# A change to a kernel

A Trainium2 kernel in raw Bass. Each change is traced through the code before it is run; then its result is given, and at the end why.

## The inputs

From the reference program:

~~~python
D_MODEL = 1024
BATCH = 1
SEQ = 256
DEPTH = 2
DEC_BATCH = 8
DEC_SEQ = 8
PAST_LEN = 1024
PAGE_SIZE = 128
HEAD_DIM = 64
N_MIX_HEADS = D_MODEL // HEAD_DIM
A_HEADS = 6
B_HEADS = 5
C_HEADS = N_MIX_HEADS - A_HEADS - B_HEADS
C_DK = 64
C_DV = HEAD_DIM
D_MIX = (A_HEADS + B_HEADS) * HEAD_DIM + C_HEADS * C_DV
D_FF = 2816
MOBA_BLOCK = 256
MOBA_TOPK = 3
MOBA_Q_BLOCK = 16
FOX_Q_BLOCK = 128
HGRN_CHUNK = 64
ROPE_THETA = 10000.0
FOX_BIAS_INIT = 2.0
EPS = 1e-6
NEG_BIG = -1e30
IN_SPLIT_SIZES = (A_HEADS * HEAD_DIM,) * 3 + (B_HEADS * HEAD_DIM,) * 3 + (B_HEADS,) + (C_HEADS * C_DK, C_HEADS * C_DK, C_HEADS * C_DV, C_HEADS * C_DV)
D_IN = sum(IN_SPLIT_SIZES)
kernel_name = 'hymba_moba_fox_hgrn2_macaron_step'
~~~

The reference program's inputs, by name, type and shape:

~~~text
x_prompt: float32 [1, 256, 1024]
x_sample: float32 [8, 8, 1024]
cache_moba_k: float32 [2, 80, 128, 6, 64]
cache_moba_v: float32 [2, 80, 128, 6, 64]
cache_fox_k: float32 [2, 80, 128, 5, 64]
cache_fox_v: float32 [2, 80, 128, 5, 64]
cache_fox_logf: float32 [2, 80, 128, 5]
state_hgrn: float32 [2, 8, 5, 64, 64]
page_table: int32 [8, 8]
norm_ffn1_g: float32 [2, 1024]
ffn1_w_gate: float32 [2, 1024, 2816]
ffn1_w_up: float32 [2, 1024, 2816]
ffn1_w_down: float32 [2, 2816, 1024]
norm_mix_g: float32 [2, 1024]
w_in: float32 [2, 1024, 3397]
fox_f_bias: float32 [2, 5]
hgrn_lb_logits: float32 [2, 320]
hgrn_norm_g: float32 [2, 64]
w_out: float32 [2, 1024, 1024]
norm_ffn2_g: float32 [2, 1024]
ffn2_w_gate: float32 [2, 1024, 2816]
ffn2_w_up: float32 [2, 1024, 2816]
ffn2_w_down: float32 [2, 2816, 1024]
norm_final_g: float32 [1024]
~~~

## The kernel

This version passes the check below. Parts that the changes do not touch are left out, as marked.

~~~python
import itertools
from contextlib import ExitStack
import numpy as np
import concourse.bass as bass
from concourse import mybir
F32 = mybir.dt.float32
F32R = mybir.dt.float32r
I32 = mybir.dt.int32
U32 = mybir.dt.uint32
ALU = mybir.AluOpType
ACT = mybir.ActivationFunctionType
AX = mybir.AxisListType
ds = bass.ds
D, SEQ, DEPTH, DB, DS = 1024, 256, 2, 8, 8
PAST, PAGE = 1024, 128
HD, AH, BH, CH = 64, 6, 5, 5
FF = 2816
NS = DB * DS
NT = SEQ + NS
KT_D = D // 128
FT = FF // 128
NPG = PAST // PAGE
NPOOL = DB * NPG * 5 // 4
BLK = 256
NBLK = PAST // BLK
EPS, NEG = 1e-6, -1e30
SCALE = HD ** -0.5
AW, BW = AH * HD, BH * HD
# ... lines 29 to 39 left out
T = {_n: _j for _j, _n in zip((0, 3, 6, 9, 12, 13, 16, 19, 22, 25, 28), ("qa", "qf", "ka", "kf", "ff", "qc", "fc", "gc", "va", "vf", "ic"))}
def _whole(n, *js):
    return [((_col[n] + 128 * j,), (T[n] + j,)) for j in js]
def _shared(low, high, at=256):
# ... lines 44 to 53 left out
Y_FIRST, Y_ROWS = (0, 128, NT - 128), (slice(0, 128), slice(0, 128), slice(128 - NS, 128))
# ... lines 55 to 117 left out
    for e, (g, at) in enumerate(((0, 0), (0, 8), (1, 0), (1, 8), (0, 16))):
# ... lines 119 to 127 left out
BLOCKS = DB * NBLK
def ring_units():
    order = []
    for L in range(DEPTH):
        order += [(L, "keys", 0, u) for u in range(3)]
        for i in range(BLOCKS):
            q, n = divmod(i, NBLK)
            if i + 1 < BLOCKS:
                order += [(L, "keys", i + 1, u) for u in range(3)]
            if q >= 1:
                order += {0: [], 1: [(L, "weights", q - 1, u) for u in range(3)], 2: [(L, "values", q - 1)], 3: [(L, "out", q - 1)]}[n]
            if i == LEVEL0:
                order += [(L, "sample", 0)]
            if i == END0:
# ... lines 142 to 153 stand in the diff
RING = 3
# ... lines 155 to 161 stand in the diff
        bank, act = ring_bank(*name), read_by_act(name)
        done[bank, act] = done.get((bank, act), 0) + 1
        reads[name] = done[bank, act]
        previous[name] = last.get(bank)
        last[bank] = name
    return reads, previous
READS, PREVIOUS = ring_reads()
class Chain:
    def __init__(self, eng, sem):
        self.eng, self.sem, self.base, self.n = eng, sem, 0, 0
# ... lines 172 to 176 left out
    def link(self, ins):
        self.mark(ins)
        self.catch_up()
# ... lines 180 to 185 left out
def trunk(nc, a, outs):
    ctx = ExitStack()
    with ctx:
        def sb(name, shape, dt=F32, into=ctx):
            return into.enter_context(nc.sbuf_tensor(name, shape, dt))
        def sem(name):
            return ctx.enter_context(nc.semaphore(name))
# ... lines 193 to 200 left out
        pages = sb("pages", [1, DB * NPG], I32)
# ... lines 202 to 209 left out
        with ExitStack() as r8:
            key_pages = sb("key_pages", [128, 4, 768], F32, r8)
# ... lines 212 to 228 left out
            hh = sb("hh", [128, FT, NT], F32R, r2)
            hl = sb("hl", [128, FT, NT], F32R, r2)
        P = sb("P", [128, 32 * NT + 64])
        pt = lambda n: P[:, n * NT:(n + 1) * NT]
        late_pages = P[:, 0:LATE * (AW + BW)].rearrange("p (n c) -> p n c", n=LATE)
        ROW_AT = [384 * n for n in (0, 2, 1, 3, 4)]
        p3 = lambda n: P[:, n * NT:(n + 3) * NT].rearrange("p (j t) -> p j t", j=3)
# ... lines 236 to 238 left out
        tokf = sb("tokf", [128, 3, BH])
        with ExitStack() as r6:
            oh = sb("oh", [128, 8, NT], F32R, r6)
            ol = sb("ol", [128, 8, NT], F32R, r6)
# ... lines 243 to 250 stand in the diff
        minus_max = sb("minus_max", [ROWS, DB, NBLK + 1])
        masked_max = sb("masked_max", [ROWS, NBLK + 1])
# ... lines 253 to 256 left out
        page_column = b[0][0:DB * NPG, 0:1 + DEPTH].bitcast(I32)
        past_logf = [b[1 + l][0:DB * NPG, 0:PAGE * BH] for l in range(DEPTH)]
        x_rows = [P[:, n * D:(n + 1) * D] for n in range(3)]
# ... lines 260 to 263 left out
        mixed = P[:, T["va"] * NT:(T["va"] + 8) * NT].rearrange("p (j t) -> p j t", j=8)
# ... lines 265 to 269 left out
        out_rows = idle[0:ROWS, 3640:3896]
        scaled = [tokp[0:ROWS, n // 2, 768 * (n % 2):768 * (n % 2) + 256] for n in range(NBLK)]
# ... lines 272 to 278 stand in the diff
        waited = sem("waited")
        small_in = sem("small_in")
# ... lines 281 to 289 left out
        vector_step, scalar_step = sem("vector_step"), sem("scalar_step")
# ... lines 291 to 309 left out
        rec_sigmoids_ready, rec_qk_ready, rec_logf_ready = (sem(n) for n in ("rec_sigmoids_ready", "rec_qk_ready", "rec_logf_ready"))
# ... lines 311 to 317 stand in the diff
        read_act = [sem(f"read_act{j}") for j in range(RING)]
        read_dve = [sem(f"read_dve{j}") for j in range(RING)]
        was_read = lambda *name: ((read_act if read_by_act(name) else read_dve)[ring_bank(*name)], READS[name])
# ... lines 321 to 323 left out
        keys_turned, block_scores_done, block_max_ready, row_max_ready, weights_ready = (
            sem(n) for n in ("keys_turned", "block_scores_done", "block_max_ready", "row_max_ready", "weights_ready"))
        products_cleared, forget_copied = sem("products_cleared"), sem("forget_copied")
        past_in, new_max_ready, new_weights_ready, factors_ready, weights_scaled = (
            sem(n) for n in ("past_in", "new_max_ready", "new_weights_ready", "factors_ready", "weights_scaled"))
# ... lines 329 to 333 left out
        out_hi_ready, out_lo_ready = sem("out_hi_ready"), sem("out_lo_ready")
# ... lines 335 to 341 stand in the diff
        wg = [a["ffn1_w_gate"], a["ffn2_w_gate"]]
# ... lines 343 to 353 left out
        def _(sp):
# ... lines 355 to 386 left out
            sp.dma_start(pages[:, :], a["page_table"].rearrange("(o b) n -> o (b n)", o=1)).then_inc(page_table_in, 16)
            sp.dma_start(K[:, 128:], a["consts"][:, 128:]).then_inc(tables_in, 16)
            sp.wait_ge(page_table_in, 16)
            for L in range(DEPTH):
# ... lines 391 to 394 left out
                for c in range(WIN_CHUNKS):
                    s = c % 2
                    parts, second = [], None
                    for j in range(min(2, WIN_TILES - 2 * c)):
                        cols, _ = TILES[2 * c + j]
                        w = 128 // len(cols)
                        parts.append((raw[s][:, :, 128 * j:128 * j + w], winv[:, ds(L * 8, 8), cols[0]:cols[0] + w]))
                        if len(cols) == 2:
                            second = raw[s][:, :, 128 * j + 64:128 * j + 128], winv[:, ds(L * 8, 8), cols[1]:cols[1] + 64]
                    fill(s, L * USES + OFF["win"] + c // 2, parts)
                    if second is not None:
# ... lines 406 to 426 stand in the diff
                        pv = outs[op].rearrange("l b (n p) h d -> p (l b n) (h d)", p=128)
                        sv = outs[os].rearrange("l b t h d -> l (b t) (h d)")
                        sp.dma_start(pv[:, ds(L * 2, 2), :], tokp[:, 0:2, g * 384:g * 384 + w]).then_inc(stored, 16)
# ... lines 430 to 443 stand in the diff
                store_tokens(KEY_OUTS, out_keys)
                sp.dma_start(outs["fox_logf_prompt"].rearrange("l b (n p) h -> p (l b n) h", p=128)[:, ds(L * 2, 2), :],
                             tokf[:, 0:2, :]).then_inc(out_keys, 16)
# ... lines 447 to 454 stand in the diff
                        if q == 1 and pg % 4 == 3:
                            sp.wait_ge(rows_copied_dve, L * 8 + 6)
                            sp.wait_ge(rows_copied_act, L * 7 + 6)
# ... lines 458 to 476 stand in the diff
                    fill(s, L * USES + USES, [(raw[s][:, :, :], gu_v(w)[:, ds(nl * 8, 8), 0:256])])
            for n in range(3):
# ... lines 479 to 482 left out
                dst = outs["y_prompt"].rearrange("b (n p) d -> (b n) p d", p=128)[n] if n < 2 else \
                    outs["y_sample"].rearrange("b t d -> (b t) d")
                sp.dma_start(dst, P[r0:r0 + rows, n * 1024:(n + 1) * 1024]).then_inc(f_out, 16)
# ... lines 486 to 492 stand in the diff
        def _(pool):
# ... lines 494 to 503 left out
            pool.wait_ge(past_sums_copied, 1)
# ... lines 505 to 517 stand in the diff
                    pool.dma_start(to[:, AW:AW + BW], vfv[:, ds(page + L * NPOOL, 1), :].rearrange("p a c -> p (a c)")).then_inc(landed, 16)
                def load_values(q, first, count):
                    for pg in range(first, first + count):
                        pool.wait_ge(values_used, (L * DB + q) * NPG + pg + 1)
                        load_page(q, pg, value_pages[:, pg, :], v_in[pg])
                def load_late_values(first, count):
# ... lines 524 to 534 stand in the diff
                pool.memset(a_blocks[:, :, :], 0.0).then_inc(products_cleared, 1)
                for i in range(BLOCKS):
                    q, n = divmod(i, NBLK)
                    if 6 <= i + 3 < BLOCKS:
                        add_past(i + 3)
                    if n >= 2 and 1 <= q < DB - 1:
                        load_values(q, 4 * (n - 2), 4)
                    if n < 2 and q == DB - 2:
# ... lines 543 to 548 stand in the diff
            def hi(s, use, nk=8, w=256, halves=0):
                act.wait_ge(raw_in[s], (use + 1) * 32)
# ... lines 551 to 553 left out
                act.activation(whi[s][:, 0:nk, 0:w], raw[s][:, 0:nk, 0:w], ACT.Copy).then_inc(hi_done[s], 1)
# ... lines 555 to 560 left out
            def split_x(w, dst, k):
# ... lines 562 to 565 left out
                act.activation(dst[:, k, :], xt(k), ACT.Copy, scale=gains[:, w * 8 + k:w * 8 + k + 1]).then_inc(xh_ready, 1)
# ... lines 567 to 619 left out
            for L in range(DEPTH):
# ... lines 621 to 623 left out
                def copy_rows(m):
# ... lines 625 to 627 left out
                    act.activation(tok(tt)[0:r, ROW_AT[g]:ROW_AT[g] + 384], PS[0:r, 7, 0:384], ACT.Copy).then_inc(rows_copied_act, 1)
                of = lambda n: b[n][:, :].rearrange("p (j t) -> p j t", j=3)
                done = lambda n: L * (WIN_TILES + 1) + 4 + PROJECTED[n]
                for c in range(2, WIN_CHUNKS):
                    hi(c % 2, L * USES + OFF["win"] + c // 2, 8, 256 if c < WIN_CHUNKS - 1 else 128,
                       L * sum(n % 2 == c % 2 for n in SHARED_CHUNKS) + sum(n % 2 == c % 2 and n <= c for n in SHARED_CHUNKS) if c in SHARED_CHUNKS else 0)
                    if c == 7:
                        act.wait_ge(win_used, done("qf"))
                        act.activation(p3(T["qf"]), p3(T["qf"]), ACT.Copy, scale=SCALE).then_inc(qf_scaled, 1)
                    if c == 9:
                        act.wait_ge(z_ready, L * 2 + 1)
                        act.activation(tmp[2][0:BH, :], tmp[1][0:BH, :], ACT.Exp, scale=-1.0).then_inc(z_exp, 1)
                        act.wait_ge(z_ready, L * 2 + 2)
                        act.activation(tmp[1][0:BH, :], tmp[2][0:BH, :], ACT.Ln).then_inc(z_exp, 1)
# ... lines 642 to 648 left out
                    if c == 12:
# ... lines 650 to 656 left out
                        act.activation(of(2), p3(T["gc"]), ACT.Sigmoid).then_inc(rec_sigmoids_ready, 1)
# ... lines 658 to 666 left out
                def copy_keys(i, u):
                    bank = ring_bank(L, "keys", i, u)
                    act.wait_ge(keys_turned, (L * BLOCKS + i) * 3 + u + 1)
                    if L * BLOCKS + i >= 2:
                        act.wait_ge(block_scores_done, L * BLOCKS + i - 1)
                    act.activation(keys_t[i % 2][:, 4 * u:4 * u + 4, :], PS[:, bank, :].rearrange("p (j c) -> p j c", j=4), ACT.Copy).then_inc(read_act[bank], 1)
# ... lines 673 to 686 left out
                def block_factors(q):
# ... lines 688 to 700 left out
                    for n in range(NBLK):
                        act.activation(scaled[n], weight_rows[:, 256 * n:256 * n + 256], ACT.Copy, scale=factors[:, n:n + 1]).then_inc(weights_scaled, 1)
                    act.activation(new_scaled, new_row_all[:, q, :], ACT.Copy, scale=factors[:, NBLK:NBLK + 1]).then_inc(weights_scaled, 1)
                def copy_weights(q):
# ... lines 705 to 709 left out
                    act.activation(weight_cols[:, 0:4, :], PS[:, bank, 0:4 * ROWS].rearrange("p (g c) -> p g c", g=4), ACT.Copy).then_inc(read_act[bank], 1)
# ... lines 711 to 717 left out
                def copy_probs(n):
# ... lines 719 to 721 left out
                    act.activation(probs_t[n % 2], PS[:, 6, 0:384], ACT.Copy).then_inc(prompt_probs_copied, 1)
# ... lines 723 to 734 left out
                def copy_cross():
                    act.wait_ge(level_products_ready, L * 9 + 9)
                    act.activation(a_cross[:, 0:2, :], PS[:, 5, 0:256].rearrange("p (h t) -> p h t", h=2), ACT.Copy).then_inc(cross_products_copied, 1)
                    act.activation(a_cross[:, 2:5, :], PS[:, 6, 0:384].rearrange("p (h t) -> p h t", h=3), ACT.Copy).then_inc(cross_products_copied, 1)
# ... lines 739 to 741 left out
                def copy_mean_squares():
                    for j in range(3):
                        bank = ring_bank(L, "squares", j)
                        act.wait_ge(rec_mean_squares_ready, L * 3 + j + 1)
                        act.activation(b[3][:, j * NT:(j + 1) * NT], PS[:, bank, 0:NT], ACT.Copy).then_inc(read_act[bank], 1)
                def rec_rstd():
                    for j in range(3):
                        act.wait_ge(*was_read(L, "squares", j))
                    ch.link(act.activation(b[3][:, :], b[3][:, :], ACT.Ln, bias=cst("eps"), scale=1.0 / HD))
                    act.activation(b[3][:, :], b[3][:, :], ACT.Exp, scale=-0.5).then_inc(rec_rstd_ready, 1)
                def prompt_out_hi():
# ... lines 753 to 758 stand in the diff
                    q, n = divmod(i, NBLK)
                    if i == END0 + 5:
                        copy_mean_squares()
                    if i + 1 < BLOCKS:
# ... lines 763 to 791 left out
                act.wait_ge(block_scores_done, (L + 1) * BLOCKS)
# ... lines 793 to 796 left out
                act.activation(oh[:, :, SEQ:NT], mixed[:, :, SEQ:NT], ACT.Copy).then_inc(out_hi_ready, 1)
                for p in range(4):
                    u = L * USES + OFF["wout"] + p
                    hi(0, u + 1, 4 if p < 3 else 8)
                    for k in (2 * p, 2 * p + 1):
# ... lines 802 to 804 left out
                        split_x(L * 3 + 2, xh, k)
                        n = L * KT_D + k
# ... lines 807 to 812 stand in the diff
            act.activation(rstd[:, 0:3], PS[:, 6, 0:3], ACT.Sqrt, bias=cst("eps"), scale=1.0 / D).then_inc(rms_ready, 1)
            act.wait_ge(rstd_ready, DEPTH * 3 + 1)
            for tt in range(3):
                r = Y_ROWS[tt]
                act.wait_ge(y_turned, tt + 1)
                act.activation(P[r, tt * 1024:tt * 1024 + 512], PS[r, tt, :], ACT.Copy, scale=rstd[r, tt:tt + 1]).then_inc(y_copied_act, 1)
        @block.vector
        def _(dve):
# ... lines 821 to 823 left out
            def give(s, n=1):
                dve.sem_inc(s, n)
# ... lines 826 to 838 left out
            def add_square(n):
                dve.wait_ge(squares_ready, n + 1)
                dve.tensor_tensor(sqsum[:, 0:NT], sqsum[:, 0:NT], tmp[n % 2][:, :], ALU.add).then_inc(squares_added, 1)
                dve.wait_ge(squares_added, n + 1)
            def accumulate(w, p, scale, s, use, after, squared=None, between=None):
                for j in range(2):
                    k = 2 * p + j
                    tile_done(dve, j, acc_ready, (w - 1) * 4 + p, s, use)
                    dve.scalar_tensor_tensor(xt(k), PS[:, 4 + k % 4, 0:NT], scale, xt(k), ALU.mult, ALU.add).then_inc(acc_used, 1)
# ... lines 848 to 864 left out
            def ffn(f, L, after):
# ... lines 866 to 870 left out
                def up(i, j):
# ... lines 872 to 876 left out
                    hs, ls = hh[:, ds(i * 2 + j, 1), :], hl[:, ds(i * 2 + j, 1), :]
                    t = tmp[2 + j][:, :].rearrange("p (o t) -> p o t", o=1)
                    link(dve.tensor_tensor(tmp[2 + j][:, :], tmp[2 + j][:, :], rstd[:, :], ALU.mult))
                    link(dve.tensor_scalar(hs, t, 1.0, None, ALU.mult))
                    dve.tensor_tensor(ls, t, hs.bitcast(F32), ALU.subtract).then_inc(h_done, 1)
# ... lines 882 to 886 left out
                    up(i, 1)
# ... lines 888 to 894 stand in the diff
                dve.wait_ge(rstd_ready, w0 + 1)
# ... lines 896 to 919 left out
            for l in range(DEPTH):
                dve.tensor_scalar(page_column[:, 1 + l:2 + l], page_column[:, 0:1], float(l * NPOOL), None, ALU.add).then_inc(page_rows_ready, 1)
# ... lines 922 to 937 left out
            for k in range(KT_D):
                dve.wait_ge(first_squares_ready, k + 1)
                dve.tensor_tensor(sqsum[:, 0:NT], sqsum[:, 0:NT], tmp[k % 4][:, :], ALU.add).then_inc(first_squares_added, 1)
# ... lines 941 to 968 left out
            for L in range(DEPTH):
# ... lines 970 to 974 left out
                def rope(n):
# ... lines 976 to 980 left out
                    dve.tensor_tensor(pt(ROPED[n]), t1[:, :], t2[:, :], ALU.add).then_inc(roped, 1)
# ... lines 982 to 986 left out
                def forget_exps():
                    dve.wait_ge(z_exp, L * 2 + 1)
                    dve.tensor_scalar(e2, e2, 1.0, None, ALU.add).then_inc(z_ready, 1)
# ... lines 990 to 1064 left out
                for t in range(WIN_TILES):
# ... lines 1066 to 1096 left out
                    if t == 23:
                        copy_rows(6)
                        if L == 0:
                            dve.wait_ge(lb_sig, 1)
                            link(dve.tensor_scalar(lbt[:, :, 3:6], lbt[:, :, 0:3], -1.0, 1.0, ALU.mult, ALU.add))
                            give(lower_bounds_ready)
# ... lines 1103 to 1108 left out
                        rec_keys(0)
                    if t % 2 == 1 and t // 2 + 2 < WIN_CHUNKS:
# ... lines 1111 to 1119 stand in the diff
                rec_keys(1)
                def copy_keys(i, u):
                    bank = ring_bank(L, "keys", i, u)
                    dve.wait_ge(keys_turned, (L * BLOCKS + i) * 3 + u + 1)
                    if L * BLOCKS + i >= 2:
                        dve.wait_ge(block_scores_done, L * BLOCKS + i - 1)
                    dve.tensor_copy(keys_t[i % 2][:, 4 * u:4 * u + 4, :], PS[:, bank, :].rearrange("p (j c) -> p j c", j=4)).then_inc(read_dve[bank], 1)
# ... lines 1127 to 1133 left out
                def block_stats(i):
                    q, n = divmod(i, NBLK)
                    dve.wait_ge(block_scores_done, L * BLOCKS + i + 1)
# ... lines 1137 to 1155 left out
                def copy_weights(q):
# ... lines 1157 to 1161 left out
                    dve.tensor_copy(weight_cols[:, 4:8, :], PS[:, bank, 0:4 * ROWS].rearrange("p (g c) -> p g c", g=4)).then_inc(read_dve[bank], 1)
                    bank = ring_bank(L, "weights", q, 2)
                    dve.wait_ge(weights_turned, 3 * Q + 3)
                    dve.tensor_copy(weight_cols[0:NS, 8, :], PS[0:NS, bank, 0:ROWS]).then_inc(read_dve[bank], 1)
                def scale_outputs(q):
# ... lines 1167 to 1171 left out
                    dve.tensor_scalar(out_rows, PS[0:ROWS, bank, 0:256], row_stats[:, 1:2], None, ALU.mult).then_inc(read_dve[bank], 1)
                def copy_outputs(q):
# ... lines 1174 to 1181 left out
                    dve.tensor_copy(mixed[half[1], 0, cols], PS[half[1], bank, ROWS + 48:ROWS + 56]).then_inc(read_dve[bank], 1)
                    dve.wait_ge(*was_read(L, "out", q))
                    ch.catch_up()
                    give(outputs_copied)
                def prompt_mask(h):
# ... lines 1187 to 1189 left out
                    dve.tensor_tensor(probs[h % 4], PS[:, 5, 0:384], cst("causal"), ALU.add).then_inc(prompt_scores_read, 1)
# ... lines 1191 to 1203 left out
                def copy_prompt_out(pr):
                    r = slice(0, 128) if pr < 5 else slice(0, 64)
                    dve.wait_ge(prompt_out_ready, L * NH + min(2 * pr + 2, NH))
                    c = 256 * (pr % 2)
                    dve.tensor_copy(mixed[r, pr, 0:SEQ], PS[r, 7, c:c + SEQ]).then_inc(prompt_out_copied, 1)
                lm = cst("lmask").rearrange("p (l t) -> p l t", l=LEVELS + 1).bitcast(I32)
                def take_samples():
# ... lines 1211 to 1213 left out
                    dve.copy_predicated(
                        a_samples[:, 0:2, :], lm[0:NS, LEVELS:LEVELS + 1, 0:NS].to_broadcast([NS, 2, NS]),
                        PS[0:NS, bank, 0:2 * NS].rearrange("p (h t) -> p h t", t=NS)).then_inc(read_dve[bank], 1)
                def take_diagonal():
# ... lines 1218 to 1222 left out
                    for g in range(3):
                        nh = 2 if g < 2 else 1
# ... lines 1225 to 1228 left out
                    dve.wait_ge(*was_read(L, "sample", 0))
# ... lines 1230 to 1279 left out
                def copy_end_keys():
                    for tt in range(3):
# ... lines 1282 to 1284 left out
                        dve.tensor_copy(end_keys_t[0:r, tt, :], PS[0:r, bank, 0:384]).then_inc(read_dve[bank], 1)
                def spread():
                    dve.wait_ge(level_products_ready, L * 9 + 9)
                    for e in range(CH):
                        dve.tensor_tensor(spread_values[e].rearrange("p (b e) -> p b e", b=DB),
                                          toks[0:NS, 4 * 384 + HCOL[e]:4 * 384 + HCOL[e] + 64].rearrange("p (o e) -> p o e", o=1).to_broadcast([NS, DB, 64]),
                                          cst("seqof")[0:NS, :].rearrange("p (b o) -> p b o", o=1).to_broadcast([NS, DB, 64]),
                                          ALU.mult).then_inc(spread_values_ready, 1)
                def copy_prompt_state():
                    bank = ring_bank(L, "prompt_state")
                    dve.wait_ge(prompt_state_ready, L + 1)
                    ch.mark(dve.tensor_copy(prompt_state[:, 0:2, :], PS[:, bank, 0:128].rearrange("p (j e) -> p j e", j=2)))
                    dve.tensor_copy(prompt_state[64:128, 2, :], PS[64:128, bank, 128:192]).then_inc(read_dve[bank], 1)
                    dve.wait_ge(*was_read(L, "prompt_state"))
                    ch.catch_up()
                    give(prompt_state_copied)
                    dve.wait_ge(rec_out_ready, L + 1)
                    for j in range(3):
                        r, n = (slice(0, 128), 128) if j < 2 else (slice(64, 128), 64)
# ... lines 1304 to 1318 stand in the diff
                        ch.mark(dve.scalar_tensor_tensor(V(4)[:, j, :], PS[:, 5 + j, 0:NT], gh[:, L:L + 1], V(3)[:, j, :], ALU.mult, ALU.mult))
                    ch.catch_up()
# ... lines 1321 to 1324 left out
                    give(mixed_ready)
# ... lines 1326 to 1328 left out
                for i in range(BLOCKS):
# ... lines 1330 to 1343 left out
                    if i == END0 + 1:
# ... lines 1345 to 1352 stand in the diff
                        copy_prompt_out((6, 8, 10, 12, 14, 15).index(i))
# ... lines 1354 to 1363 left out
                    if i == END0 - 2:
# ... lines 1365 to 1399 left out
            for tt in range(3):
                r = Y_ROWS[tt]
                dve.wait_ge(y_turned, 3 + tt + 1)
                dve.tensor_scalar(P[r, tt * 1024 + 512:tt * 1024 + 1024], PS[r, 3 + tt, :], rstd[r, tt:tt + 1], None, ALU.mult).then_inc(y_copied_dve, 1)
        @block.tensor
        def _(te):
            ident = cst("ident")
            def dense(out, wslot, cols, rhs, ktiles, start, stop, x_ready=None):
                hs, ls = rhs
# ... lines 1409 to 1422 left out
            def ffn(f, L):
# ... lines 1424 to 1428 left out
                def gate_up(i, first):
                    n0 = L * 2 * FT + f * FT + i * 2
                    for s in range(2):
                        chunk(s, u0 + i)
                        for j in range(2):
                            te.wait_ge(gate_scaled if s == 0 else up_used, n0 + j + 1)
                            dense(PS[:, 2 * s + j, 0:NT], s, slice(128 * j, 128 * j + 128), x, kts, True, True,
                                  (xl_ready, w * KT_D) if first and s == 0 and j == 0 else None).then_inc(w_free[s] if j else (gate_ready, up_ready)[s], 1)
# ... lines 1437 to 1471 left out
            def turn_y(ks, bank):
                te.wait_ge(y_scaled, ks[-1] + 1)
                for tt in range(3):
                    for k in ks:
                        at = k * NT + Y_FIRST[tt]
# ... lines 1477 to 1502 left out
            for L in range(DEPTH):
# ... lines 1504 to 1510 left out
                def turn_rows(m):
# ... lines 1512 to 1521 left out
                    for j in range(3):
                        at = (t0 + j) * NT + tt * 128
                        last = te.transpose(PS[0:r, 6 + m % 2, 128 * j:128 * j + 128], P[:, at:at + r], ident)
                    last.then_inc(rows_turned, 1)
                def turn_forget():
# ... lines 1527 to 1529 left out
                    for tt in range(3):
                        at, r = T["ff"] * NT + tt * 128, 128 if tt < 2 else NS
                        te.transpose(PS[0:r, 5, 8 * tt:8 * tt + BH], P[0:BH, at:at + r], ident[0:BH, 0:BH])
                    te.transpose(PS[0:NS, 5, 24:24 + BH], ncn[:, SEQ:NT], ident[0:BH, 0:BH]).then_inc(forget_turned, 1)
# ... lines 1534 to 1582 left out
                def ring(*name):
                    if PREVIOUS[name]:
                        te.wait_ge(*was_read(*PREVIOUS[name]))
                    settle(te)
                    return ring_bank(*name)
                def turn_keys(i, u):
                    q, n = divmod(i, NBLK)
                    bank = ring(L, "keys", i, u)
# ... lines 1591 to 1605 stand in the diff
                for u in range(3):
                    turn_keys(0, u)
                turn_rows(14)
                def block_scores(i):
                    q, n = divmod(i, NBLK)
                    Q = L * DB + q
                    for u in range(3):
                        te.wait_ge(*was_read(L, "keys", i, u))
                    if L * BLOCKS + i >= 2:
                        te.wait_ge(weights_ready, L * BLOCKS + i - 1)
                    settle(te)
                    o = [PS[32 * g:32 * g + w, 3 + n % 2, 256 * (n // 2):256 * (n // 2) + 256] for g, w in enumerate(GROUP_ROWS)]
# ... lines 1618 to 1622 left out
                def turn_weights(q):
# ... lines 1624 to 1633 left out
                    te.transpose(PS[0:NS, bank, 0:ROWS], new_scaled, ident[0:ROWS, 0:ROWS]).then_inc(weights_turned, 1)
                def values(q):
                    Q = L * DB + q
                    for u in range(3):
                        te.wait_ge(*was_read(L, "weights", q, u))
                    bank = ring(L, "values", q)
                    groups = [slice(32 * g, 32 * g + w) for g, w in enumerate(GROUP_ROWS)]
                    for pg in range(NPG):
                        late = q == DB - 1 and pg < LATE
                        page = (late_pages if late else value_pages)[:, pg, :]
# ... lines 1644 to 1656 left out
                def turn_outputs(q):
                    te.wait_ge(*was_read(L, "values", q))
# ... lines 1659 to 1686 left out
                def prompt_out(n):
                    pr, hf = divmod(n, 2)
                    te.wait_ge(prompt_probs_copied, L * NH + n + 1)
                    if pr and hf == 0:
                        te.wait_ge(prompt_out_copied, L * 6 + pr)
# ... lines 1692 to 1763 left out
                def rec_state_sums():
                    te.wait_ge(states_in, L * 48 + 48)
# ... lines 1766 to 1773 left out
                def prompt_states():
                    for tt in range(2):
                        te.wait_ge(*was_read(L, "end_keys", tt))
# ... lines 1777 to 1783 left out
                def state_products():
                    te.wait_ge(*was_read(L, "end_keys", 2))
                    te.wait_ge(spread_values_ready, L * CH + CH)
                    for j in range(3):
                        bank = ring(L, "states", j)
                        for e, (je, hf) in enumerate(HEADS5):
                            if je == j:
                                r = slice(64 * hf, 64 * hf + 64)
                                last = te.matmul(PS[r, bank, :], end_keys_t[0:NS, 2, HCOL[e]:HCOL[e] + 64], spread_values[e], start=True, stop=True)
                        last.then_inc(state_products_ready, 1)
# ... lines 1794 to 1801 left out
                for i in range(BLOCKS):
# ... lines 1803 to 1821 left out
                    if i == END0:
                        turn_end_keys()
                    if i == END0 + 1:
                        rec_own_sums()
# ... lines 1826 to 1838 stand in the diff
                    for dp in range(2):
                        for s in range(2):
# ... lines 1841 to 1845 left out
                            for j in range(2):
                                if s == 0:
                                    te.wait_ge(acc_used, L * 24 + 8 + m * 4 + 2 * dp + j + 1)
                                last = dense(PS[:, 4 + 2 * dp + j, 0:NT], s, slice(128 * j, 128 * j + 128), (oh, ol), kts, s == 0, s == 1)
                                if j == 1:
# ... lines 1851 to 1856 stand in the diff
                last = te.matmul(PS[:, 6, tt:tt + 1], sqsum[:, Y_FIRST[tt]:Y_FIRST[tt] + 128], cst("ones")[:, 0:1], start=True, stop=True)
# ... lines 1858 to 1862 left out
OUTS = [("y_prompt", (1, SEQ, D)), ("y_sample", (DB, DS, D)),
        ("moba_k_prompt", (DEPTH, 1, SEQ, AH, HD)), ("moba_v_prompt", (DEPTH, 1, SEQ, AH, HD)),
        ("fox_k_prompt", (DEPTH, 1, SEQ, BH, HD)), ("fox_v_prompt", (DEPTH, 1, SEQ, BH, HD)),
        ("fox_logf_prompt", (DEPTH, 1, SEQ, BH)), ("hgrn_state_prompt", (DEPTH, 1, CH, HD, HD)),
# ... lines 1867 to 1869 left out
def kernel(**inputs):
# ... lines 1871 to 1878 left out
    outs = {n: nc.dram_tensor("out_" + n, s, F32, kind="ExternalOutput").ap() for n, s in OUTS}
# ... lines 1880 to 1882 left out
~~~

## The check

Each version is built for the chip and then run in the instruction-level simulator with its race detector on. The run must end, and the outputs must be finite and agree with the reference within bounds. A version can fail by a data race, a semaphore race, a deadlock, NaN or inf, wrong values, a read of memory that it has not written, or a refusal by the build. The simulator fills memory that was never written with NaN and refuses most reads of bytes that still belong to an earlier tile.

## Change 1, to the kernel above

~~~diff
--- before.py
+++ after.py
@@ -142,12 +142,11 @@
                 order += [(L, "end_keys", tt) for tt in range(3)]
             if i == END0 + 2:
                 order += [(L, "prompt_state")]
-            if i == END0 + 3:
-                order += [(L, "states", j) for j in range(3)]
             if i == END0 + 4:
                 order += [(L, "squares", j) for j in range(3)]
         q = DB - 1
         order += [(L, "weights", q, u) for u in range(3)] + [(L, "values", q), (L, "out", q)]
+        order += [(L, "states", j) for j in range(3)]
     return order
 LEVEL0 = 15
 END0 = LEVEL0 + 9
@@ -155,7 +154,7 @@
 UNIT = {name: n for n, name in enumerate(ring_units())}
 ring_bank = lambda *name: UNIT[name] % RING
 def read_by_act(name):
-    return name[1] == "squares" or name[1] == "keys" and name[3] != 1 or name[1] == "weights" and name[3] == 0
+    return name[1] in ("squares", "states") or name[1] == "keys" and name[3] != 1 or name[1] == "weights" and name[3] == 0
 def ring_reads():
     reads, previous, done, last = {}, {}, {}, {}
     for name in ring_units():
@@ -243,8 +242,6 @@
         b = [sb(f"b{i}", [128, 3 * NT]) for i in range(5)]
         end_keys_t = sb("end_keys_t", [128, 3, 384])
         states = sb("states", [128, 3, DB, 64])
-        early_pages = states[:, :, :, :].rearrange("p j b e -> p (j b e)").rearrange("p (n c) -> p n c", n=2)
-        EARLY = (4, 5)
         new_row_all = sb("new_row_all", [ROWS, DB, NS])
         gate_bias = sb("gate_bias", [ROWS, NBLK + 1])
         gate_sums = sb("gate_sums", [64, 4, NBLK])
@@ -272,7 +269,8 @@
         new_scaled = toks[0:ROWS, 0:NS]
         past_of = past[:, :].rearrange("p (l h b g) -> p l b g h", l=DEPTH, h=BH, b=DB)
         newb = b[4][0:NS, 0:DB * ROWS].rearrange("p (b c) -> p b c", b=DB)
-        spread_values = [x[0:NS, 0:512] for x in (b[0], P[:, T["qc"] * NT:], P[:, T["fc"] * NT:], b[3], b[2])]
+        state_sums = P[:, 0:3 * 512].rearrange("p (j b e) -> p j b e", j=3, b=DB)
+        spread_values = [P[0:NS, at:at + 512] for at in ((T["kf"] + 2) * NT, T["qc"] * NT, T["qc"] * NT + 512, T["qc"] * NT + 1024, (T["ic"] + 2) * NT)]
         a_blocks = idle[:, 2352:2352 + CH * 256].rearrange("p (h t) -> p h t", h=CH)
         a_cross = idle[:, 0:CH * 128].rearrange("p (h t) -> p h t", h=CH)
         PS = ctx.enter_context(nc.psum_tensor("PS", [128, 8, 512], F32))
@@ -311,7 +309,9 @@
         decay_logs_ready, decays_ready, level_factors_ready, level_products_ready, level_products_taken, cross_products_copied = (sem(n) for n in ("decay_logs_ready", "decays_ready", "level_factors_ready", "level_products_ready", "level_products_taken", "cross_products_copied"))
         end_keys_ready, end_keys_turned, end_keys_copied, rec_out_ready, rec_squares_ready, rec_mean_squares_ready, rec_rstd_ready, rec_out_done, mixed_ready = (
             sem(n) for n in ("end_keys_ready", "end_keys_turned", "end_keys_copied", "rec_out_ready", "rec_squares_ready", "rec_mean_squares_ready", "rec_rstd_ready", "rec_out_done", "mixed_ready"))
-        spread_values_ready, sample_states_done, states_in = (sem(n) for n in ("spread_values_ready", "sample_states_done", "states_in"))
+        spread_values_ready, states_decayed, sample_states_done, states_in = (
+            sem(n) for n in ("spread_values_ready", "states_decayed", "sample_states_done", "states_in"))
+        out_samples = sem("out_samples")
         prompt_state_ready, prompt_state_copied, state_products_ready = (sem(n) for n in ("prompt_state_ready", "prompt_state_copied", "state_products_ready"))
         k_in = [sem(f"k_in{j}") for j in range(4)]
         v_in = [sem(f"v_in{j}") for j in range(NPG)]
@@ -335,7 +335,6 @@
         y_turned, y_copied_act, y_copied_dve, f_out = sem("y_turned"), sem("y_copied_act"), sem("y_copied_dve"), sem("y_out")
         first_squares_ready, first_squares_added = sem("first_squares_ready"), sem("first_squares_added")
         out_tok, out_keys, out_st = sem("out_tok"), sem("out_keys"), sem("out_state")
-        early_k_in = sem("early_k_in")
         squares_ready, squares_added = sem("squares_ready"), sem("squares_added")
         block = ctx.enter_context(nc.Block())
         SMALL = DEPTH * 6
@@ -406,21 +405,17 @@
                         sp.dma_start(*second).then_inc(second_half_in[s], 16)
                 kmv = a["cache_moba_k"].rearrange("l n p h d -> p (l n) (h d)")
                 kfv = a["cache_fox_k"].rearrange("l n p h d -> p (l n) (h d)")
-                def load_page(q, pg, to, landed):
-                    page = sp.value_load(pages[0:1, q * NPG + pg:q * NPG + pg + 1], min_val=0, max_val=NPOOL - 1)
-                    sp.dma_start(to[:, 0:AW], kmv[:, ds(page + L * NPOOL, 1), :].rearrange("p a c -> p (a c)")).then_inc(landed, 16)
-                    sp.dma_start(to[:, AW:AW + BW], kfv[:, ds(page + L * NPOOL, 1), :].rearrange("p a c -> p (a c)")).then_inc(landed, 16)
                 def key_page(q, pg):
                     Q, s = L * DB + q, pg % 4
                     if q == 0 and pg < 4:
                         for w in range(2):
                             sp.wait_ge(split_done[w], L * USES + OFF["wout"] + 1)
-                    elif q == 1 and pg < 2:
-                        sp.wait_ge(keys_turned, 3 * (L * BLOCKS) + 2 + pg)
                     else:
                         block, a_ = divmod(Q * NPG + pg - 4, 2)
                         sp.wait_ge(keys_turned, 3 * block + 2 + a_)
-                    load_page(q, pg, key_pages[:, s, :], k_in[s])
+                    page = sp.value_load(pages[0:1, q * NPG + pg:q * NPG + pg + 1], min_val=0, max_val=NPOOL - 1)
+                    sp.dma_start(key_pages[:, s, 0:AW], kmv[:, ds(page + L * NPOOL, 1), :].rearrange("p a c -> p (a c)")).then_inc(k_in[s], 16)
+                    sp.dma_start(key_pages[:, s, AW:AW + BW], kfv[:, ds(page + L * NPOOL, 1), :].rearrange("p a c -> p (a c)")).then_inc(k_in[s], 16)
                 def store_tokens(groups, stored):
                     for g in groups:
                         op, os, w = TOKEN_OUTS[g]
@@ -430,14 +425,12 @@
                         sp.dma_start(sv[ds(L, 1), :, :].rearrange("l t c -> (l t) c"), toks[0:NS, g * 384:g * 384 + w]).then_inc(stored, 16)
                 def load_states():
                     sp.wait_ge(win_used, L * (WIN_TILES + 1) + WIN_TILES + 5)
+                    if L:
+                        sp.wait_ge(out_samples, L * 48)
                     for j, hs in enumerate((0, 2, 3)):
                         sp.dma_start(states[:, j, :, :],
                                      a["state_hgrn"][ds(L, 1), :, hs:hs + 2, :, :].rearrange("l b h d e -> (l h d) b e")
                                      ).then_inc(states_in, 16)
-                if L:
-                    sp.wait_ge(out_st, L * 96)
-                for n, pg in enumerate(EARLY):
-                    load_page(0, pg, early_pages[:, n, :], early_k_in)
                 sp.wait_ge(forget_copied, L + 1)
                 sp.wait_ge(rows_copied_dve, L * 8 + 3)
                 sp.wait_ge(rows_copied_act, L * 7 + 3)
@@ -447,8 +440,7 @@
                 sp.dma_start(outs["fox_logf_sample"].rearrange("l b t h -> l (b t) h")[ds(L, 1), :, :].rearrange("l t h -> (l t) h"),
                              tokf[0:NS, 2, :]).then_inc(out_keys, 16)
                 for pg in range(NPG):
-                    if pg not in EARLY:
-                        key_page(0, pg)
+                    key_page(0, pg)
                 for q in range(1, DB):
                     for pg in range(NPG):
                         key_page(q, pg)
@@ -458,19 +450,20 @@
                             store_tokens((VALUE_OUTS[pg // 4],), out_tok)
                         if (q, pg) == (3, 3):
                             load_states()
+                state_heads = ((0, 0), (2, 0), (4, 64))
                 sp.wait_ge(prompt_state_copied, L + 1)
-                sp.wait_ge(sample_states_done, L + 1)
-                for j, (hs, p0) in enumerate(((0, 0), (2, 0), (4, 64))):
-                    nh = 2 - p0 // 64
-                    sp.dma_start(outs["hgrn_state_prompt"][ds(L, 1), 0, hs:hs + nh, :, :].rearrange("l h d e -> (l h d) e"),
+                for j, (hs, p0) in enumerate(state_heads):
+                    sp.dma_start(outs["hgrn_state_prompt"][ds(L, 1), 0, hs:hs + 2 - p0 // 64, :, :].rearrange("l h d e -> (l h d) e"),
                                  prompt_state[p0:128, j, :]).then_inc(out_st, 16)
-                    sp.dma_start(outs["hgrn_state_sample"][ds(L, 1), :, hs:hs + nh, :, :].rearrange("l b h d e -> (l h d) b e"),
-                                 states[p0:128, j, :, :]).then_inc(out_st, 16)
                 sp.wait_ge(keys_turned, (L + 1) * BLOCKS * 3)
                 for m in range(4):
                     wout_chunks(L, m)
                 with sp.Fori(0, GU) as i:
                     gu_chunk(1, L, i)
+                sp.wait_ge(sample_states_done, L * 3 + 3)
+                for j, (hs, p0) in enumerate(state_heads):
+                    sp.dma_start(outs["hgrn_state_sample"][ds(L, 1), :, hs:hs + 2 - p0 // 64, :, :].rearrange("l b h d e -> (l h d) b e"),
+                                 states[p0:128, j, :, :]).then_inc(out_samples, 16)
                 down_chunks(1, L)
                 nl = L * -1 + 1
                 for s, w in ((0, wg[0]), (1, wu[0])):
@@ -486,7 +479,8 @@
             sp.wait_ge(f_out, 48)
             sp.wait_ge(out_tok, 4 * 16 * DEPTH)
             sp.wait_ge(out_keys, 6 * 16 * DEPTH)
-            sp.wait_ge(out_st, 6 * 16 * DEPTH)
+            sp.wait_ge(out_st, 3 * 16 * DEPTH)
+            sp.wait_ge(out_samples, 3 * 16 * DEPTH)
             for s in range(2):
                 sp.wait_ge(raw_in[s], 32 * (DEPTH * USES + 1))
         @block.gpsimd
@@ -505,13 +499,12 @@
             for L in range(DEPTH):
                 def add_past(i):
                     q, n = divmod(i, NBLK)
-                    if i < 3:
+                    if i < 2:
                         pool.wait_ge(pads_cleared, L + 1)
                     else:
                         pool.wait_ge(keys_turned, 3 * (L * BLOCKS + i - 1))
                     pg = 2 * (n % 2)
-                    to = early_pages if i == 2 else key_pages[:, pg:pg + 2, :]
-                    pool.tensor_copy(to[:, :, AW + BW:AW + BW + BH], past_of[:, L, q, 2 * n:2 * n + 2, :]).then_inc(past_in, 1)
+                    pool.tensor_copy(key_pages[:, pg:pg + 2, AW + BW:AW + BW + BH], past_of[:, L, q, 2 * n:2 * n + 2, :]).then_inc(past_in, 1)
                 def load_page(q, pg, to, landed):
                     page = pool.value_load(pages[0:1, q * NPG + pg:q * NPG + pg + 1], min_val=0, max_val=NPOOL - 1)
                     pool.dma_start(to[:, 0:AW], vmv[:, ds(page + L * NPOOL, 1), :].rearrange("p a c -> p (a c)")).then_inc(landed, 16)
@@ -524,11 +517,11 @@
                     pool.wait_ge(prompt_scores_ready, (L + 1) * NH)
                     for pg in range(first, first + count):
                         load_page(DB - 1, pg, late_pages[:, pg, :], v_in[pg])
-                for i in range(3):
-                    add_past(i)
+                add_past(0)
+                add_past(1)
                 pool.wait_ge(win_used, L * (WIN_TILES + 1) + WIN_TILES + 5)
                 settle(pool)
-                for i, first, count in ((3, 0, 2), (4, 2, 2), (5, 4, 2)):
+                for i, first, count in ((2, 0, 1), (3, 1, 1), (4, 2, 2), (5, 4, 2)):
                     load_values(0, first, count)
                     add_past(i)
                 load_values(0, 6, 2)
@@ -543,6 +536,13 @@
                         load_late_values(3 * n, 3 - n)
                     if n == 2 and q == DB - 1:
                         load_values(q, LATE, NPG - LATE)
+                pool.wait_ge(states_decayed, L + 1)
+                for j in range(3):
+                    r = slice(0, 128) if j < 2 else slice(64, 128)
+                    pool.wait_ge(*was_read(L, "states", j))
+                    if j:
+                        pool.wait_ge(sample_states_done, L * 3 + j)
+                    pool.tensor_tensor(states[r, j, :, :], states[r, j, :, :], state_sums[r, j, :, :], ALU.add).then_inc(sample_states_done, 1)
         @block.scalar
         def _(act):
             ch = Chain(act, scalar_step)
@@ -753,6 +753,11 @@
                     act.wait_ge(mixed_ready, L + 1)
                     act.wait_ge(prompt_out_copied, L * 6 + 6)
                     act.activation(oh[:, :, 0:SEQ], mixed[:, :, 0:SEQ], ACT.Copy).then_inc(out_hi_ready, 1)
+                def copy_state_sums(j):
+                    r = slice(0, 128) if j < 2 else slice(64, 128)
+                    bank = ring_bank(L, "states", j)
+                    act.wait_ge(state_products_ready, L * 3 + j + 1)
+                    act.activation(state_sums[r, j, :, :], PS[r, bank, :].rearrange("p (b e) -> p b e", b=DB), ACT.Copy).then_inc(read_act[bank], 1)
                 copy_keys(0, 0)
                 copy_keys(0, 2)
                 for i in range(BLOCKS):
@@ -807,6 +812,8 @@
                         if n >= 2:
                             act.wait_ge(squares_added, n - 1)
                         act.activation(tmp[k % 2][:, :], xt(k), ACT.Square).then_inc(squares_ready, 1)
+                    if p < 3:
+                        copy_state_sums(p)
                 ffn(1, L, xh if L + 1 < DEPTH else None)
             ch.link(act.activation(junk[:, :], cst("eps"), ACT.Sqrt))
             act.wait_ge(ms_ready, DEPTH * 3 + 1)
@@ -888,7 +895,8 @@
                 if f == 1:
                     dve.wait_ge(out_tok, L * 64 + 64)
                     dve.wait_ge(out_keys, L * 96 + 96)
-                    dve.wait_ge(out_st, L * 96 + 96)
+                    dve.wait_ge(out_st, L * 48 + 48)
+                    dve.wait_ge(sample_states_done, L * 3 + 3)
                 if w0:
                     lo(1, u0)
                 norm(w0)
@@ -1111,9 +1119,6 @@
                         c = t // 2 + 2
                         lo(c % 2, L * USES + OFF["win"] + c // 2, 8, 256 if c < WIN_CHUNKS - 1 else 128)
                     if t == 23:
-                        if L:
-                            dve.wait_ge(out_st, L * 96)
-                        link(dve.memset(early_pages[:, :, AW + BW:], 0.0))
                         link(dve.memset(key_pages[:, :, AW + BW:], 0.0))
                         give(pads_cleared)
                 give(win_used)
@@ -1304,15 +1309,7 @@
                         ch.mark(dve.tensor_tensor(states[r, j, :, :], states[r, j, :, :],
                                                   state_decay[r, j, :].rearrange("p (b o) -> p b o", o=1).to_broadcast([n, DB, 64]), ALU.mult))
                     ch.catch_up()
-                def sample_states():
-                    for j in range(3):
-                        r = slice(0, 128) if j < 2 else slice(64, 128)
-                        bank = ring_bank(L, "states", j)
-                        dve.wait_ge(state_products_ready, L * 3 + j + 1)
-                        dve.tensor_tensor(states[r, j, :, :], states[r, j, :, :], PS[r, bank, :].rearrange("p (b e) -> p b e", b=DB), ALU.add).then_inc(read_dve[bank], 1)
-                    for j in range(3):
-                        dve.wait_ge(*was_read(L, "states", j))
-                    give(sample_states_done)
+                    give(states_decayed)
                 def rec_outputs():
                     dve.wait_ge(rec_rstd_ready, L + 1)
                     for j in range(3):
@@ -1345,8 +1342,6 @@
                         copy_end_keys()
                     if i == END0 + 3:
                         copy_prompt_state()
-                    if i == END0 + 4:
-                        sample_states()
                     if i + 1 < BLOCKS:
                         copy_keys(i + 1, 1)
                     if i in (6, 8, 10, 12, 14, 15):
@@ -1591,15 +1586,11 @@
                     for j in range(4):
                         a_, pr = divmod(4 * u + j, 6)
                         pg = 2 * n + a_
-                        early = q == 0 and pg in EARLY
-                        if (j == 0 or pr == 0) and early:
-                            te.wait_ge(early_k_in, (L + 1) * 64)
-                        elif j == 0 or pr == 0:
-                            skipped = L + 1 if q or pg > EARLY[-1] else L
-                            te.wait_ge(k_in[pg % 4], ((L * DB + q) * 2 + pg // 4 + 1 - (skipped if pg % 4 < 2 else 0)) * 32)
+                        if j == 0 or pr == 0:
+                            te.wait_ge(k_in[pg % 4], ((L * DB + q) * 2 + pg // 4) * 32 + 32)
                         if u == 0 and j == 0:
                             te.wait_ge(past_in, L * BLOCKS + i + 1)
-                        last = te.transpose(PS[:, bank, 128 * j:128 * j + 128], (early_pages[:, pg - EARLY[0], :] if early else key_pages[:, pg % 4, :])[:, 128 * pr:128 * pr + 128], ident)
+                        last = te.transpose(PS[:, bank, 128 * j:128 * j + 128], key_pages[:, pg % 4, 128 * pr:128 * pr + 128], ident)
                     last.then_inc(keys_turned, 1)
                 turn_rows(12)
                 turn_rows(13)
@@ -1826,13 +1817,12 @@
                     if i == END0 + 2:
                         rec_state_sums()
                         prompt_states()
-                    if i == END0 + 3:
-                        state_products()
                     if i == END0 + 4:
                         mean_squares()
                 turn_weights(DB - 1)
                 values(DB - 1)
                 turn_outputs(DB - 1)
+                state_products()
                 te.wait_ge(out_lo_ready, L * 2 + 2)
                 settle(te)
                 with te.Fori(0, 2) as m:
@@ -1851,6 +1841,8 @@
                                     last.then_inc(w_free[s], 1)
                                 elif s == 1:
                                     last.then_inc(acc_ready, 1)
+                for j in range(3):
+                    te.wait_ge(*was_read(L, "states", j))
                 ffn(1, L)
             te.wait_ge(sqsum_ready, DEPTH * 3 + 1)
             for tt in range(3):
~~~

### Trace

1. Hunks in order.
   - Ring order: the three `states` units go from END0+3 to the end of a layer, and `read_by_act` gains "states".
   - `early_pages` and `EARLY` go.
   - `state_sums` is new at P columns 0:1536. The five `spread_values` all move into P.
   - Semaphores `states_decayed` and `out_samples` come, `early_k_in` goes.
   - SP: every key page goes through `key_page`. `load_states` waits `out_samples`. Prompt state stores (`out_st`, 48 per layer) split from sample stores (`out_samples`, 48 per layer), the latter after the gate/up loop. Final waits follow.
   - Pool: `add_past(2)` moves after the first value load. A tail adds `state_sums` into `states`.
   - ACT: `copy_state_sums(p)` for p 0..2 in the out-projection.
   - DVE: new waits before ffn 1, `sample_states` and the early pads go, `give(states_decayed)` comes.
   - PE: `k_in` thresholds, `state_products` after `turn_outputs(DB - 1)`, waits before `ffn(1, L)`.

2. Ring arithmetic. Units per layer: keys 96, weights 24, values 8, out 8, sample 1, end_keys 3, prompt_state 1, states 3, squares 3 = 147 = 49*3. Units after the old position shift by 3, so banks do not change. The last units are weights u2 at 141 (bank 0), values 142 (bank 1), out 143 (bank 2), states 144..146 (banks 0, 1, 2). `ring` makes PE wait on the read of each of those predecessors. ACT's reads in a layer (keys, weights and squares, then states in the out-projection) come in the order of `ring_units`, so READS agrees for `read_act`. The DVE loses its states reads on both sides.

3. Do the bank reads collide with PE? The out-projection writes `PS[:, 4 + 2 * dp + j, ...]`, banks 4 to 7. ffn writes `PS[:, 2 * s + j, ...]`, banks 0 to 3, and PE now waits `was_read(L, "states", j)` for all three first. ACT reads only after `state_products_ready` L*3+j+1, which is attached to the last matmul of each j. For j = 2 only partitions 64:128 are written and only those are read. Closed.

4. `state_sums` against P. `load_late_values(3 * n, 3 - n)` gives pages 0..2 and 3..4, so LATE is 5 and `late_pages` is P[0:3520]. These pages are read by `values(DB-1)`, earlier on PE than `state_products`. The Trainium skill says matmuls complete in program order, so the semaphore covers those reads. The next writer of these bytes may be hh/hl, opened in a stack whose space P may share; the DVE waits `sample_states_done` L*3+3 before ffn 1, after the last Pool read. Closed.

5. `spread_values` bytes. kf+2 = 11 gives 3520:4032, starting exactly where `late_pages` ends. qc = 13 gives 4160:4672, 4672:5184, 5184:5696. ic+2 = 30 gives 9600:10112. `mixed` is 7040:9600, and P has 32*320+64 = 10304 columns. There is no overlap with late pages or mixed, and none with each other.

6. Is old content still needed there? The old version overwrote 4160:4672 (all of qc tile 13) and 5120:5632 (all of fc tile 16) at the same moment, after level product 9. Tiles 14 and 15, and columns 192:256 of tile 17, are the same quantities for other head pairs. kf tile 11 serves prompt scores, and the late pages already overwrite the kf tiles below it from q = 6, after all prompt scores. The last prompt output copy is at i = 15, while spread follows product 9. ff tile 12 is transposed by `turn_forget` early. What lives in tile 31 (9920:10112), if anything, is in omitted lines; no printed line places a tensor there.

7. Do spread values survive until the delayed `state_products`? The old b[0], b[3], b[2] would not: `oh`/`ol` close before b opens, so 20480 bytes of oh/ol lie over b (19200) and the first 1280 bytes of `end_keys_t`. The matmul reads `end_keys_t[0:NS, 2, :]`, which starts at 19200+3072 = 22272, beyond 20480. `states` starts at 23808, also beyond. P columns from 3520 are not written by ACT's `state_sums` (end 1536). This question closes on the sizes.

8. Key pages. Without early pages each slot receives two pages per q, 32 each. PE waits ((L*8+q)*2 + pg//4)*32+32: q=0 pg=0 gives 32, pg=4 gives 64, q=1 pg=0 gives 96, and L=1 q=7 pg=7 gives 1024 = 32*32. SP reuse: q=0 pg=4 yields block 0, a_=0, `keys_turned` >= 2. Page 0 is transposes 0..5, in units 0 and 1, so 2 suffices. pg=5 needs 3. q=1 pg=0 gives divmod(4,2) = block 2, threshold 8, correct. The second load of a slot is issued only after the first was awaited, so the shared semaphore cannot be filled early.

9. `add_past(2)` writes slots 0 and 1, columns 704:709, after `keys_turned` >= 3*(L*32+1), that is block 0 finished. The pads were zeroed by the memset at t = 23 and page DMAs write only 0:704. Is there a cycle? PE needs `past_in` 2 for block 1 (given before any new wait) and 3 for block 2. Pool before it needs `win_used`, given by the DVE after its last tile, and one value slot. `values_used` >= 1 in layer 0 needs an initial grant whose line is omitted; the old order needed it before `add_past(3)`, one block later. In layer 1 the threshold 65 is at most what the old stream had to reach too. Nothing printed makes it depend on block 2.

10. Pool tail. `states_decayed` follows `ch.catch_up()`, so the decays have landed. PE's read of the old state precedes `rec_out_ready`, which the decay awaits. The add has both inputs and output in SBUF at equal partitions, so no PSUM operand reaches GpSimd, which the Trainium skill forbids. Each j after the first waits L*3+j of its own semaphore; SP stores after L*3+3.

11. Deadlock over the tail. DVE ffn 1 waits Pool, Pool waits ACT copies 0..2, ACT copies wait PE's `state_products` and, through `split_x`, the out-projection, whose weight chunks SP issues before the `sample_states_done` wait. The gate/up loop on SP can stall on slots until the DVE enters ffn 1, but nothing in Pool's tail needs that loop. No cycle.

12. `states` reuse. The sample store reads `states` during ffn 1. hh+hl take 56320 bytes; P alone is 41216, and `states` lies at least 23808 further, 65024, if both start at one base. The allocations at lines 212-228 are omitted. The next `load_states` waits `out_samples` >= 48. `out_st` thresholds 48 and 96 match 3 stores per layer; the final `out_samples` wait is 96, also right.

13. Weighing. Counts, banks, aliases and waits all agree. The riskiest new access is ACT's write of `state_sums` over the late value pages, closed by `state_products_ready` following `values(DB - 1)` on PE. Residual doubt rests on omitted occupants of P near column 9920 and on the initial `values_used` grant. The forecast is that the version passes.

Verdict before the run: it passes the check (chance of passing: 80 in 100).

### Result

The version passed the check. It also gave the right result on a Trainium2 chip.

## Why change 1 passed

A near version failed with a data race:

~~~text
RaceCondition: Single-core race (core 0)
WRITE(hh) without proper synchronization with prior op READ(P) which is Pool instruction #170, but this WRITE is only synchronized with Pool instructions through #162.
Prior Instruction I-4636 :  PL TensorTensor wait:S[read_act0]>=25 out=[dt.float32@states_set:[[1536, 128], [1, 512]]] in=[dt.float32@states_set:[[1536, 128], [1, 512]], dt.float32@P_set:[[10304, 128], [1, 512]]] op=AluOpType.add  update:S[sample_states_done]++1
[cut]
~~~

From that version to this one:

~~~diff
--- before.py
+++ after.py
@@ -897,4 +897,5 @@
                     dve.wait_ge(out_keys, L * 96 + 96)
                     dve.wait_ge(out_st, L * 48 + 48)
+                    dve.wait_ge(sample_states_done, L * 3 + 3)
                 if w0:
                     lo(1, u0)
~~~

The place most easily broken is the end of a layer. Pool now computes `states[r, j, :, :] + state_sums[r, j, :, :]`, and `state_sums` is `P[:, 0:3 * 512]`. Soon afterwards the DVE starts `ffn(1, L)` and writes `hh`, whose bytes overlap P, as the near version's message shows. Pool's reads must therefore end before the first `hh` write.

One line on the DVE orders this: `dve.wait_ge(sample_states_done, L * 3 + 3)`. Each Pool add increments `sample_states_done` once on completion, three per layer, so the wait covers all three.

The near version lacks only that line. Its message names Pool #170, a TensorTensor that reads P and increments `sample_states_done`, against a WRITE(hh) synchronized only through Pool #162. The wait `read_act0>=25` fits j = 0, whose ring unit 144 of the layer lies in bank 0. PE's `te.wait_ge(*was_read(L, "states", j))` orders ACT's PSUM reads, not Pool's reads of P. The SP store wait on `sample_states_done` does not hold back the DVE's first `hh` write. Before the change the DVE did the add itself, reading PSUM, so Pool did not read P here.

The rule comes from the message: a write over bytes that another engine still reads needs a synchronized order. The Trainium skill's architecture page likewise calls unsynced concurrent access a real hazard.

The trace in hindsight. Step 4 decided it: it named `hh`/`hl` as the next writer of the `state_sums` bytes and the DVE wait at L*3+3 as the guard. Step 10 supports it with the per-j increments. Step 13 ranked another access as riskiest, the ACT write over the late pages.

Step 1 is false in "The five `spread_values` all move into P". Two of the five, at `T["qc"]` and `T["fc"]`, were already in P, and the first of those keeps its start. Only the three in `b[0]`, `b[3]` and `b[2]` enter P.

Steps 4, 6, 9 and 12 leaned on left-out lines. The message confirms that `hh` and P overlap. The passing run removes the doubts about P near column 9920, the initial `values_used` grant, and `states` under `hh`/`hl`, as far as the check can show.

To carry over. When an add moves from one engine to another and its operand is a new view of a buffer whose bytes a later phase reuses, check that the later phase's first writer is ordered after the completion of the new reader itself (here by a wait on its increment), not only after the copy that fed it.
